# A change to a kernel

A Trainium2 kernel in Tile. Each change is traced through the code before it is run; then its result is given, and at the end why.

## The inputs

From the reference program:

~~~python
D_MODEL = 2048
BATCH = 1
SEQ = 256
DEPTH = 2
EPS = 1e-5
RWKV_HEAD = 64
RWKV_HEADS = D_MODEL // 2 // RWKV_HEAD
RWKV_DIM = RWKV_HEADS * RWKV_HEAD
DECAY_LORA = 64
ICLR_LORA = 64
GATE_LORA = 128
RWKV_LN_EPS = 64e-5
RWKV_PROJ = 3 * RWKV_DIM + DECAY_LORA + ICLR_LORA + GATE_LORA
RWKV_SPLITS = [RWKV_DIM, 2 * RWKV_DIM, 3 * RWKV_DIM, 3 * RWKV_DIM + DECAY_LORA,
               3 * RWKV_DIM + DECAY_LORA + ICLR_LORA]
GDN_HEAD = 128
GDN_HEADS = D_MODEL // 2 // GDN_HEAD
GDN_DIM = GDN_HEADS * GDN_HEAD
GDN_CONV = 4
GDN_CHUNK = 64
GDN_PROJ = 4 * GDN_DIM + 2 * GDN_HEADS
MIX_DIM = RWKV_DIM + GDN_DIM
PROJ_EVEN = RWKV_PROJ + GDN_PROJ
SSM_DINNER = 2 * D_MODEL
SSM_HEAD = 64
SSM_HEADS = SSM_DINNER // SSM_HEAD
SSM_GROUPS = 8
SSM_STATE = 128
SSM_CONV = 4
SSM_CHUNK = 128
SSM_CONV_DIM = SSM_DINNER + 2 * SSM_GROUPS * SSM_STATE
SSM_PROJ = SSM_DINNER + SSM_CONV_DIM + SSM_HEADS
FFN_HIDDEN = ((8 * D_MODEL + 767) // 768) * 256
~~~

The reference program's inputs, by name, type and shape:

~~~text
x: float32 [1, 256, 2048]
c: float32 [1, 2048]
ada_mix_w: float32 [2, 2048, 6144]
ada_mix_b: float32 [2, 6144]
ada_ffn_w: float32 [2, 2048, 6144]
ada_ffn_b: float32 [2, 6144]
hg_w_in: float32 [1, 2048, 7440]
hg_w_out: float32 [1, 2048, 2048]
rwkv_mu: float32 [1, 3328]
rwkv_w0: float32 [1, 1024]
rwkv_w2: float32 [1, 64, 1024]
rwkv_a0: float32 [1, 1024]
rwkv_a2: float32 [1, 64, 1024]
rwkv_g2: float32 [1, 128, 1024]
rwkv_k_k: float32 [1, 1024]
rwkv_k_a: float32 [1, 1024]
rwkv_r_k: float32 [1, 16, 64]
rwkv_ln_w: float32 [1, 1024]
rwkv_ln_b: float32 [1, 1024]
gdn_conv_w: float32 [1, 4, 3072]
gdn_a_log: float32 [1, 8]
gdn_dt_bias: float32 [1, 8]
gdn_norm_w: float32 [1, 128]
ssm_w_in: float32 [1, 2048, 10304]
ssm_conv_w: float32 [1, 4, 6144]
ssm_conv_b: float32 [1, 6144]
ssm_dt_bias: float32 [1, 64]
ssm_a_log: float32 [1, 64]
ssm_d: float32 [1, 64]
ssm_norm_w: float32 [1, 4096]
ssm_w_out: float32 [1, 4096, 2048]
ffn_w1: float32 [2, 2048, 5632]
ffn_w3: float32 [2, 2048, 5632]
ffn_w2: float32 [2, 5632, 2048]
final_norm_w: float32 [2048]
~~~

## The kernel

This version passes the check below. Parts that the changes do not touch are left out, as marked.

~~~python
import math
from contextlib import ExitStack
import numpy as np
import concourse.bass as bass
import concourse.tile as tile
from concourse import mybir
from concourse._compat import with_exitstack
F32 = mybir.dt.float32
F32R = mybir.dt.float32r
AF = mybir.ActivationFunctionType
ALU = mybir.AluOpType
AX = mybir.AxisListType
PSUM = bass.MemoryType.PSUM
DRAM = bass.MemoryType.DRAM
P = 128
T = 256
KT = 16
NH = 44
NHH = 22
EPS = 1e-5
KAPPA = -0.5 * math.exp(-0.5)
_COLS = [
# ... lines 23 to 26 left out
COL = {}
_n = 0
for _k, _w in _COLS:
    COL[_k] = _n
    _n += _w
NPRM = _n
_ROWS = [("gal", 8), ("gdt", 8), ("sal", 64), ("sdt", 64)]
ROW = {}
_n = 0
for _k, _w in _ROWS:
    ROW[_k] = _n
    _n += _w
NROW = _n
_CST = [("ident", 128), ("tri", 128), ("gmask", 384), ("lvl", 64 * 3), ("id16", 256),
        ("blk2", 64), ("ones", 128), ("smask", 258)]
CST = {}
_n = 0
for _k, _w in _CST:
    CST[_k] = _n
    _n += _w
NCST = _n
LEVELS = (16, 32, 64)
RAW = 3
HALF = 3
FLIGHT = 3
AHEAD = 0.0
BACKLOG = 2500.0
def _constants():
    c = np.zeros((P, NCST), np.float32)
    i = np.arange(P)
    c[:, CST["ident"]:CST["ident"] + P] = np.eye(P)
    tri = (i[:, None] <= i[None, :]).astype(np.float32)
    c[:, CST["tri"]:CST["tri"] + P] = tri
    strict = (i[:, None] < i[None, :]).astype(np.float32)
    c[:, CST["gmask"]:CST["gmask"] + 384] = np.concatenate([tri, strict, tri], 1)
    for n, b in enumerate(LEVELS):
        cols = [j for j in range(P) if (j // b) % 2 == 0]
        m = np.zeros((P, 64), np.float32)
        for q, j in enumerate(cols):
            m[:, q] = (i // b == j // b + 1)
        c[:, CST["lvl"] + 64 * n:CST["lvl"] + 64 * (n + 1)] = m
    c[:, CST["id16"]:CST["id16"] + 256] = np.eye(16, dtype=np.float32).reshape(1, 256)
    c[:64, CST["blk2"]] = 1.0
    c[64:, CST["blk2"] + 1] = 1.0
    c[:, CST["ones"]:CST["ones"] + P] = 1.0
    sm = np.ones((P, 258), np.float32)
    sm[:, 0] = 0.0
    sm[:, 129] = 0.0
    c[:, CST["smask"]:CST["smask"] + 258] = sm
    return c
def _tiles(w, cols=None):
    k, n = w.shape
    return np.ascontiguousarray(
        w.reshape(k // P, P, n // P, P).transpose(2, 1, 0, 3))
def _percol(v):
    v = np.asarray(v)
    return np.ascontiguousarray(v.reshape(-1, P).T)
def prepare(i):
# ... lines 85 to 112 left out
    for j in range(8):
        for q in range(3):
            order.append(w[:, 1024 * q + P * j:1024 * q + P * (j + 1)])
    for j in range(8):
        for q in range(3):
            o = 3328 + 1024 * q + P * j
            order.append(w[:, o:o + P])
    order.append(w[:, 3328 + 3072:3328 + 4096])
    d["hgin"] = _tiles(np.concatenate(order, 1))
    d["hgout"] = _tiles(i["hg_w_out"][0])
    w = i["ssm_w_in"][0]
    zz = w[:, :4096].reshape(-1, 8, 512)
    xx = w[:, 4096:8192].reshape(-1, 8, 512)
    bb = w[:, 8192:9216].reshape(-1, 8, 128)
    cc = w[:, 9216:10240].reshape(-1, 8, 128)
    order = [w[:, 10240:], np.zeros((2048, 64), np.float32)]
    for g in range(8):
        order += [bb[:, g], cc[:, g], xx[:, g]]
        if g >= 1:
            order.append(zz[:, g - 1])
    order.append(zz[:, 7])
    d["ssin"] = _tiles(np.concatenate(order, 1))
    so = _tiles(i["ssm_w_out"][0])
    d["ssout"] = np.ascontiguousarray(
        so.reshape(16, P, 2, 16, P).transpose(2, 0, 1, 3, 4))
    w13 = [np.stack([_tiles(i["ffn_w1"][l]), _tiles(i["ffn_w3"][l])], 1) for l in range(2)]
    d["w13"] = np.stack(w13)
    w2 = [_tiles(i["ffn_w2"][l]).reshape(16, P, 2, 2, 11, P).transpose(2, 0, 3, 1, 4, 5)
          for l in range(2)]
    d["w2"] = np.ascontiguousarray(np.stack(w2))
    return d
class Clock:
    SEM = 140.0
    def __init__(self):
        self.free, self.wr, self.rd, self.alias, self.mark, self.dma = {}, {}, {}, {}, 0.0, 0.0
        self.last = {}
    def at(self, eng):
        return self.free.get(eng, 0.0)
    @staticmethod
    def n(x):
        r = 1
        for _, k in list(x.ap)[1:]:
            r *= k
        return r
    def keys(self, x):
        b = getattr(x, "bass_ap", None)
        if b is None:
            return []
        q = b.tensor
        name = self.alias.get(q.name, q.name)
        ap = list(b.ap)
        if not name.startswith(("h", "y", "x", "t", "g", "R", "M")) or len(ap) < 2:
            return [name]
        f = 1
        for k in list(q.shape)[1:]:
            f *= k
        o = b.offset % f
        e = o + sum((k - 1) * st for st, k in ap[1:])
        return [(name, z) for z in range(o // 256, e // 256 + 1)]
    def cost(self, i, name):
        e = i.engine
        o = i.outs[0]
        n = max(self.n(x) for x in list(i.outs) + list(i.ins) if getattr(x, "ap", None))
        t = mybir.EngineType
        if e == t.PE:
            nn, m = self.n(o), self.n(i.ins[1])
            if name == "transpose":
                return 109.0
            if i.ins[0].dtype == F32R:
                return max(107.0, 0.425 * nn)
            return max(430.0 if nn < 60 and m > 64 else 214.0 if m > 64 else 121.0, 1.68 * nn)
        if e == t.DVE:
            ps = any(getattr(getattr(x, "bass_ap", None), "tensor", None) is not None
                     and x.bass_ap.tensor.name.startswith("bank") for x in list(i.outs) + list(i.ins))
            if name in ("tensor_scalar", "tensor_copy") and not ps:
                return 65.0 + 0.53 * n
            return (130.0 if name == "scalar_tensor_tensor" else 70.0) + 1.05 * n
        if e == t.Activation:
            return 95.0 + 0.83 * n
        if e == t.Pool:
            return 500.0 if n <= 16 else 120.0 + (4.0 if name == "tensor_scalar" else 2.4) * n
        return 60.0
    def issue(self, i, name):
        e = i.engine
        t = self.at(e)
        dma = "DMA" in type(i).__name__
        for x in i.ins:
            for k in self.keys(x):
                w = self.wr.get(k)
                if w is not None:
                    t = max(t, w[0] + (0.0 if w[1] == e else self.SEM))
        for x in i.outs:
            for k in self.keys(x):
                for d in (self.wr, self.rd):
                    w = d.get(k)
                    if w is not None:
                        t = max(t, w[0] + (0.0 if w[1] == e else self.SEM))
        if dma:
            self.free[e] = t + 470.0
            by = 4 * max(self.n(x) * list(x.ap)[0][1] for x in (i.outs[0], i.ins[0]))
            self.dma = max(self.dma, t + 1300.0) + by / 360.0
            end = self.dma + 950.0
            e = "dma"
        else:
            end = t + self.cost(i, name)
            self.free[e] = end
        for x in i.ins:
            for k in self.keys(x):
                self.rd[k] = max(self.rd.get(k, (0.0, e)), (end, e), key=lambda q: q[0])
        for x in i.outs:
            for k in self.keys(x):
                self.wr[k] = (end, e)
        self.mark = max(self.mark, end)
class Ordered:
    def __init__(self, tc, eng, clock):
        self._tc, self._eng, self._clock = tc, eng, clock
        self._last = clock.last
    def __getattr__(self, name):
        f = getattr(self._eng, name)
        def call(*a, **k):
            n = len(self._tc.nc.cur_bb.bb.instructions)
            r = f(*a, **k)
            for i in self._tc.nc.cur_bb.bb.instructions[n:]:
                p = self._last.get(i.engine)
                if p is not None:
                    self._tc.add_manual_dep(
                        i, p, mybir.DependencyInfo(mybir.DependencyClass.NoSync,
                                                   mybir.DependencyReason.DATA),
                        reason="program order")
                self._last[i.engine] = i.name
# ... lines 243 to 246 left out
    def __init__(self, gen, main, after):
        self.gen, self.main, self.after = gen, main, after
        self.ready, self.done, self.wait = 0.0, False, None
@with_exitstack
def trunk(ctx: ExitStack, tc: tile.TileContext, I, out):
    nc = tc.nc
    clock = Clock()
    V, S, G, PE, SP = (Ordered(tc, e, clock) for e in (nc.vector, nc.scalar, nc.gpsimd, nc.tensor, nc.sync))
    pool = lambda name, bufs=1, **k: ctx.enter_context(tc.tile_pool(name=name, bufs=bufs, **k))
    cp = pool("cp")
    wp = pool("wp")
    mp = pool("mp")
# ... lines 259 to 262 left out
    ET = mybir.EngineType
    def nm(s):
        uid[0] += 1
        return f"{s}_{uid[0]}"
    def mm(out_, lhsT, rhs, start, stop):
        PE.matmul(out_, lhsT, rhs, start=start, stop=stop)
    def tp(out_, in_):
        k = in_.shape[0]
        PE.transpose(out_, in_, ident[0:k, 0:k])
    banks = [pp_.tile([P, 512], F32, name=f"bank{q}") for q in range(8)]
    bname = [b.name if hasattr(b, 'name') else b.tensor.name for b in banks]
    busy = set()
    mine = [[]]
    def bank(keep=False):
        q = min((q for q in range(8) if q not in busy),
                key=lambda q: max(d.get(bname[q], (0.0,))[0] for d in (clock.wr, clock.rd)))
        busy.add(q)
        if not keep:
            mine[-1].append(q)
        return banks[q]
    def release(t):
        busy.discard(next(q for q in range(8) if banks[q] is t))
    def step(c):
        mine.append([])
        m, clock.mark = clock.mark, 0.0
        try:
            c.wait = next(c.gen)
        except StopIteration:
            c.done = True
            chains.remove(c)
        c.ready = max(clock.mark, c.ready)
        clock.mark = m
        busy.difference_update(mine.pop())
    def blocked(c):
        return any(not a.done for a in c.after) or (c.wait is not None and not c.wait())
    def run():
        again = True
        while again:
            again = False
            pe = clock.at(ET.PE)
            for c in list(chains):
                if blocked(c) or c.ready > pe + AHEAD:
                    continue
                if max(clock.at(ET.DVE), clock.at(ET.Activation)) > pe + BACKLOG:
                    return
                step(c)
                again = True
                break
    def spawn(gen, main=False, after=()):
        c = Chain(gen, main, list(after))
        c.ready = clock.at(ET.PE)
        chains.append(c)
        return c
    def force(stop):
        while not stop():
            step(min((c for c in chains if not blocked(c)), key=lambda c: c.ready))
    def start(gen, after=()):
        room(FLIGHT - 1)
        c = spawn(gen, True, after)
        run()
        return c
    def room(n):
        force(lambda: sum(c.main for c in chains) <= n)
    def drain():
        force(lambda: not chains)
    x_in = tc.tile_pool(name="xin", bufs=1, side="right", reuse_waits="tile")
    x0 = x_in.__enter__().tile([P, KT, T], F32, name="xin")
    cst = cp.tile([P, NCST], F32, name="cst")
    prm = cp.tile([P, NPRM], F32, name="prm")
    rows = cp.tile([P, NROW], F32, name="rows")
    silc = cp.tile([P, 2048], F32, name="silc")
    SP.dma_start(silc, I["crow"].to_broadcast([P, 2048]))
    S.dma_start(x0, I["xT"])
    S.dma_start(cst, I["cst"])
    S.dma_start(prm, I["prm"])
    S.dma_start(rows, I["rows"].to_broadcast([P, NROW]))
    S.activation(silc, silc, AF.Silu)
    hhi = cp.tile([P, KT, T], F32R, name="hhi")
    hlo = cp.tile([P, KT, T], F32R, name="hlo")
    h2 = (hhi, hlo)
    def K(name, n=None):
        w = dict(_CST)[name] if n is None else n
        return cst[:, CST[name]:CST[name] + w]
    ident, tri = K("ident"), K("tri")
    ones1 = K("ones", 64)
    def prc(name, j=0, n=1):
        return prm[:, COL[name] + j:COL[name] + j + n]
    def rowc(name):
        o = ROW[name]
        return rows[:, o:o + dict(_ROWS)[name]]
    half_neg = cp.tile([P, 32], F32, name="half_neg")
    G.memset(half_neg, -0.5)
    half_pos = cp.tile([P, 32], F32, name="half_pos")
    G.memset(half_pos, 0.5)
    mod = cp.tile([P, 4, 48], F32, name="mod")
    seq = []
    def plan(weights, adas):
        a, n = list(adas), len(weights)
        per, c = len(a) / max(n, 1), 0.0
        for w in weights:
            seq.append(("w",) + w)
            c += per
            while a and c >= 1.0:
                seq.append(("a",) + a.pop(0))
                c -= 1.0
        seq.extend(("a",) + q for q in a)
    ada_of = lambda l, qs: [(l, q, n) for q in qs for n in range(16)]
    KA, KM = 12, 5
    w_in0 = [(I["hgin"][n], KT) for n in range(59)]
    w_out0 = [(I["hgout"][m, :, 0:KA], KA) for m in range(KM)]
    w_out0 += [(I["hgout"][m, :, KA:KT], KT - KA) for m in range(KM)]
    w_out0 += [(I["hgout"][m], KT) for m in range(KM, 16)]
    w_in1 = [(I["ssin"][n], KT) for n in range(81)]
    w_out1 = [(I["ssout"][h, m], KT) for h in range(2) for m in range(16)]
    def w_ffn(li):
        r = []
        for half in range(2):
            r += [(I["w13"][li, NHH * half + j, q], KT) for j in range(NHH) for q in range(2)]
            r += [(I["w2"][li, half, m, q], 11) for m in range(16) for q in range(2)]
        return r
    plan([], ada_of(0, (1, 0)))
    plan(w_in0 + w_out0, ada_of(0, (2,)) + ada_of(1, (1, 0)))
    plan(w_ffn(0), ada_of(1, (2,)) + ada_of(2, (1, 0, 2)))
    plan(w_in1 + w_out1, ada_of(3, (1, 0)))
    plan(w_ffn(1)[:44], ada_of(3, (2,)))
    plan(w_ffn(1)[44:], [])
    st = {"raw": 0, "item": 0, "off": 0}
    raws, halves = {}, []
    after_ada = {}
    def issue_raw():
        while st["raw"] < len(seq) and st["raw"] < st["item"] + RAW:
            it = seq[st["raw"]]
            raw = wp.tile([P, 2048], F32, tag="raw", name=nm("raw"), bufs=RAW)
            if it[0] == "w":
                SP.dma_start(raw[:, :it[2] * P], it[1])
            else:
                SP.dma_start(raw, I["ada"][it[1], 16 * it[2] + it[3]])
            raws[st["raw"]] = raw
            st["raw"] += 1
    def ada_row(raw, l, q, n):
        pt = cp.tile([P, 2], F32, tag="adap", name=nm("adap"), bufs=4)
        for e in range(2):
            es = slice(1024 * e, 1024 * (e + 1))
            V.tensor_tensor_reduce(raw[:, es], raw[:, es], silc[:, es], 1.0, 0.0, ALU.mult, ALU.add,
                                   pt[:, e:e + 1])
        m = mod[:, l, 16 * q + n:16 * q + n + 1]
        V.scalar_tensor_tensor(m, pt[:, 0:1], prc("adab", 48 * l + 16 * q + n), pt[:, 1:2],
                               ALU.add, ALU.add)
        if q == 1:
            V.tensor_scalar(m, m, 1.0, None, ALU.add)
        if (l, q, n) in after_ada:
            after_ada.pop((l, q, n))()
    def split_next():
        while st["item"] < len(seq):
            issue_raw()
            i = st["item"]
            it, raw = seq[i], raws[i]
            if it[0] == "a":
                ada_row(raw, *it[1:])
                raws.pop(i)
                st["item"] += 1
                continue
            n = min(8, it[2] - st["off"])
            a, b = st["off"] * P, (st["off"] + n) * P
            hi = wp.tile([P, 1024], F32R, tag="whi", name=nm("whi"), bufs=HALF)
            lo = wp.tile([P, 1024], F32R, tag="wlo", name=nm("wlo"), bufs=HALF)
            S.activation(hi[:, :b - a], raw[:, a:b], AF.Copy)
            V.tensor_tensor(lo[:, :b - a], raw[:, a:b], hi[:, :b - a].bitcast(F32), ALU.subtract)
            halves.append((hi, lo, n))
            st["off"] += n
            if st["off"] == it[2]:
                st["off"] = 0
                st["item"] += 1
                raws.pop(i)
            issue_raw()
            return
    def prefetch():
        while len(halves) < HALF - 1 and st["item"] < len(seq):
            split_next()
    def lin_tile(ps, act, kts, first=True, last=True):
        ahi, alo = act
        kts = list(kts)
        done = 0
        while done < len(kts):
            if not halves:
                split_next()
            hi, lo, n = halves.pop(0)
            prefetch()
            for i in range(n):
                kt = kts[done + i]
                wh = hi[:, i * P:(i + 1) * P]
                a, z = first and done + i == 0, last and done + i == len(kts) - 1
                PE.matmul(ps, wh, ahi[:, kt, :], start=a, stop=False)
                PE.matmul(ps, wh, alo[:, kt, :], start=False, stop=False)
                PE.matmul(ps, lo[:, i * P:(i + 1) * P], ahi[:, kt, :], start=False, stop=z)
                if i % 2 == 1:
                    run()
            done += n
    def split(hi, lo, src):
        S.activation(hi, src, AF.Copy)
        V.tensor_tensor(lo, src, hi.bitcast(F32), ALU.subtract)
    def rpow(o, ps, n, scale, eps, expo=half_neg):
        t = mp.tile([P, 32], F32, tag="rpow", name=nm("rpow"), bufs=4)
        V.tensor_scalar(t[:, :n], ps, scale, eps, ALU.mult, ALU.add)
        G.tensor_tensor(o, t[:, :n], expo[:, :n], ALU.pow)
    def bcast_tok(rb, rst):
        for n in range(2):
            mm(rb[:, n * P:(n + 1) * P], rst[:, n:n + 1].to_broadcast([P, P]), ident, True, True)
    sqa = {}
    def sq_add(src, kt):
        sq = mp.tile([P, T], F32, tag="sq", name=nm("sq"), bufs=2)
        S.activation(sq, src, AF.Square)
        if kt == 0:
            sqa["a"] = cp.tile([P, T], F32, tag="sqacc", name=nm("sqacc"), bufs=1)
            V.tensor_copy(sqa["a"], sq)
        else:
            V.tensor_tensor(sqa["a"], sqa["a"], sq, ALU.add)
    def rstd_x():
        ps = bank(True)
        for n in range(2):
            mm(ps[:, 64 * n:64 * n + 64], sqa["a"][:, n * P:(n + 1) * P], ones1, True, True)
        r = cp.tile([P, 2], F32, tag="rstd", name=nm("rstd"), bufs=2)
        rpow(r, ps[:, 0:128:64], 2, 1.0 / 2048, EPS)
        release(ps)
        rb = bank(True)
        bcast_tok(rb, r)
        return rb
    def scaled(l, t, x, kt):
        G.tensor_scalar(t[:, kt, :], x[:, kt, :], mod[:, l, 16 + kt:17 + kt], None, ALU.mult)
    def shifted(l, u, kt):
        sh = mod[:, l, kt:kt + 1]
        S.activation(hhi[:, kt, :], u, AF.Identity, bias=sh)
        V.scalar_tensor_tensor(hlo[:, kt, :], u, sh, hhi[:, kt, :].bitcast(F32), ALU.add, ALU.subtract)
    def norm_mod(l, t):
        rb = rstd_x()
        for kt in range(KT):
            V.tensor_tensor(t[:, kt, :], t[:, kt, :], rb[:, :T], ALU.mult)
            shifted(l, t[:, kt, :], kt)
        release(rb)
    def out_tile(l, m, ps, x, nxt=None):
        V.scalar_tensor_tensor(x[:, m, :], ps[:, 0:T], mod[:, l, 32 + m:33 + m], x[:, m, :],
                               ALU.mult, ALU.add)
        release(ps)
        if nxt is not None:
            sq_add(x[:, m, :], m)
            if nxt[0] < 4:
                scaled(nxt[0], nxt[1], x, m)
    def ffn(l, x, t):
        with tc.tile_pool(name=f"ffn{l}", bufs=1, reuse_waits="tile") as fp:
            ghi = fp.tile([P, NHH, T], F32R, name=f"ghi{l}")
            glo = fp.tile([P, NHH, T], F32R, name=f"glo{l}")
            for half in range(2):
                for jj in range(NHH):
                    ps = bank(True)
                    for q in range(2):
                        lin_tile(ps[:, q * T:(q + 1) * T], h2, range(KT))
                    s = fp.tile([P, T], F32, tag="fs", name=nm("fs"), bufs=2)
                    g = fp.tile([P, T], F32, tag="fg", name=nm("fg"), bufs=2)
                    S.activation(s, ps[:, 0:T], AF.Silu)
                    V.tensor_tensor(g, s, ps[:, T:2 * T], ALU.mult)
                    release(ps)
                    split(ghi[:, jj, :], glo[:, jj, :], g)
                for m in range(16):
                    ps = bank(True)
                    for q in range(2):
                        lin_tile(ps[:, 0:T], (ghi, glo), range(11 * q, 11 * q + 11), q == 0, q == 1)
                    out_tile(l, m, ps, x, (l + 1, t) if half == 1 else None)
    WB = [11]
    def work(mx, n=T):
        return mx.tile([P, 260], F32, tag="w", name=nm("w"), bufs=WB[0])[:, :n]
    def keeper(mx, two, three=()):
        def t(s, n=T):
            if s in two:
                return mx.tile([P, 512], F32, tag="d", name=nm("d" + s), bufs=7)[:, :n]
            if n <= 16:
                return mx.tile([P, 16], F32, tag="s" + s, name=nm("s" + s), bufs=4)[:, :n]
            return work(mx, n)
        return t
    ring, lane = [0], []
    MS = P * P + P
    scrA = [dr.tile([4 * MS], F32, name=f"scrA{q}") for q in range(FLIGHT)]
    scrU = [dr.tile([4 * MS], F32, name=f"scrU{q}") for q in range(FLIGHT)]
    def diag(q):
        return q.rearrange("(l r) -> l r", r=MS // 8)[:, 0:16 * P].rearrange(
            "l (s c) -> l s c", c=P)[:, :, 0:16]
    def flat(q):
        return q.rearrange("(m r) -> m r", m=4)[:, 0:P * P].rearrange("m (p c) -> p m c", p=P)
    m3 = lambda q: q.rearrange("p (m c) -> p m c", m=4)
    def tri_inverse(zt, ip, nAT, res):
        U = ip.tile([P, 512], F32, tag="U", name=nm("U"), bufs=FLIGHT)
        Tm = ip.tile([P, 512], F32, tag="Tm", name=nm("Tm"), bufs=2)
        res.append(U)
        r = ring[0] % FLIGHT
        ring[0] += 1
        yield
        SP.dma_start(flat(scrA[r]), m3(nAT))
        yield lambda: not lane
        lane.append(1)
        L = ip.tile([32, 256], F32, tag="La", name=nm("La"), bufs=1)
        W = ip.tile([32, 256], F32, tag="Wa", name=nm("Wa"), bufs=1)
        X = ip.tile([32, 256], F32, tag="Xa", name=nm("Xa"), bufs=1)
# ... lines 564 to 566 left out
        for s_ in range(15):
            sh = [32, s_ + 1, 15 - s_]
            G.tensor_tensor(x3[:, 0:s_ + 1, s_ + 1:], w3[:, 0:s_ + 1, s_:s_ + 1].to_broadcast(sh),
                            l3[:, s_:s_ + 1, s_ + 1:].to_broadcast(sh), ALU.mult)
            G.tensor_tensor(w3[:, 0:s_ + 1, s_ + 1:], w3[:, 0:s_ + 1, s_ + 1:],
                            x3[:, 0:s_ + 1, s_ + 1:], ALU.add)
            yield
        yield
        SP.dma_start(diag(scrU[r]), w3)
        lane.pop()
        yield
        SP.dma_start(m3(U), flat(scrU[r]))
# ... lines 579 to 581 left out
        for n, b in enumerate(LEVELS):
            ev = lambda t: t.rearrange("p (q e b) -> p q e b", e=2, b=b)[:, :, 0, :]
            od = lambda t: t.rearrange("p (q e b) -> p q e b", e=2, b=b)[:, :, 1, :]
            cm = lambda t: t.rearrange("p (q b) -> p q b", b=b)
            ps = bank()
            for m in range(4):
                mm(cm(ps[:, 64 * m:64 * m + 64]), nAT[:, P * m:P * m + P], ev(Tm[:, P * m:P * m + P]),
                   True, True)
            Z = zt[n]
            lm = cst[:, CST["lvl"] + 64 * n:CST["lvl"] + 64 * (n + 1)].rearrange("p (q b) -> p q b", b=b)
            m4 = lambda t: t.rearrange("p (m q) b -> p m q b", m=4)
            lm = lm.unsqueeze(1).to_broadcast([P, 4, 64 // b, b])
            V.tensor_tensor(m4(ev(Z)), m4(cm(ps[:, 0:256])), lm, ALU.mult)
# ... lines 595 to 609 left out
    def softplus(o, v, n, sp):
        t = lambda s: work(sp, n)
        a, e, s, q, p = t("a"), t("e"), t("s"), t("q"), t("p")
        V.scalar_tensor_tensor(a, v, -1.0, v, ALU.mult, ALU.max)
        S.activation(e, a, AF.Exp, scale=-1.0)
        V.tensor_scalar(s, e, 2.0, None, ALU.add)
# ... lines 616 to 623 left out
        V.tensor_scalar(p, p, 2.0, None, ALU.mult)
        V.scalar_tensor_tensor(o, v, 0.0, p, ALU.max, ALU.add)
    pads = {}
    def pad_tiles(mx, name, shape, n, zero):
        pads[name] = [[mx.tile(shape, F32, name=f"{name}{q}") for q in range(n)], 0]
        for q in pads[name][0]:
            G.memset(zero(q), 0.0)
    def pad(name):
        p = pads[name]
        p[1] += 1
        return p[0][p[1] % len(p[0])]
    def conv_silu(mx, ps, items):
        tl = []
        for o, src, w, bias in items:
            c, y = pad("pad"), work(mx)
            S.activation(c[:, 3:], src, AF.Copy)
            if bias is None:
                S.activation(y, src, AF.Copy, scale=w[3])
            else:
                S.activation(y, src, AF.Identity, scale=w[3], bias=bias)
            tl.append((c, y))
        release(ps)
        yield
# ... lines 647 to 651 left out
        for (o, src, w, bias), (c, y) in zip(items, tl):
            th.append(work(mx))
            S.activation(th[-1], y, AF.Tanh, scale=0.5)
        yield
        for (o, src, w, bias), (c, y), z in zip(items, tl, th):
            V.scalar_tensor_tensor(o, z, 1.0, y, ALU.add, ALU.mult)
    def taps(wname, i, n):
        return [prc(wname, q * n + i) for q in range(4)]
    def tok_proj(n, mx):
        ps = bank(True)
        lin_tile(ps[:, 0:T], h2, range(KT))
        f = work(mx)
        S.activation(f[0:n, :], ps[0:n, 0:T], AF.Copy)
        release(ps)
        return f
    def tok_major(f, n):
        o = bank()
        for c in range(2):
            tp(o[:, c * n:(c + 1) * n], f[0:n, c * P:(c + 1) * P])
        return o
    n2 = lambda q: q.rearrange("p (n t) -> p n t", n=2)
    xg = {}
    def open_x(name, src=None):
        xg[name] = tc.tile_pool(name=name, bufs=1, side="right", reuse_waits="tile")
        x = xg[name].__enter__().tile([P, KT, T], F32, name=name)
        if src is not None:
            SP.dma_start(x, src)
        return x
    def close_x(name):
        xg[name].__exit__(None, None, None)
    def layer0():
        with tc.tile_pool(name="y0", bufs=1, reuse_waits="tile") as yp:
            ymix = yp.tile([P, KT, T], F32, name="ymix0")
            with tc.tile_pool(name="mi0", bufs=1, reuse_waits="tile") as ip, \
                    tc.tile_pool(name="mx0", bufs=1, reuse_waits="tile") as mx:
                need = mixer0(ymix, mx, ip)
                force(lambda: all(c.done for c in need))
                for kt in range(KA):
                    split(hhi[:, kt, :], hlo[:, kt, :], ymix[:, kt, :])
# ... lines 691 to 698 left out
            for m in range(16):
                if m < KM:
                    ps = pss[m]
                    lin_tile(ps[:, 0:T], h2, range(KA, KT), False, True)
                else:
                    ps = bank(True)
                    lin_tile(ps[:, 0:T], h2, range(KT))
                out_tile(0, m, ps, x, (1, t))
        return x, t
    def mixer0(ymix, mx, ip):
        zt = []
        for b in LEVELS:
            z = ip.tile([P, 512], F32, name=f"z0_{b}")
            G.memset(z, 0.0)
            zt.append(z)
        for q in range(FLIGHT):
            SP.dma_start(flat(scrU[q]), m3(zt[0]))
            for z in (scrU[q], scrA[q]):
                SP.dma_start(z.rearrange("(m r) -> m r", m=4)[:, P * P:], zt[0][0:4, 0:P])
        pad_tiles(mx, "pad", [P, T + 3], 4, lambda q: q[:, 0:3])
        pad_tiles(mx, "thw", [P, 258], 2, lambda q: n2(q)[:, :, 0:1])
        pad_tiles(mx, "S0", [P, P], FLIGHT, lambda q: q)
        pre = mx.tile([P, 26 + 16 + 8], F32, name="pre0")
        omu, hw0, ha0, hka = pre[:, :26], pre[:, 26:34], pre[:, 34:42], pre[:, 42:50]
# ... lines 723 to 726 left out
        oka = mx.tile([P, 8], F32, name="oka")
        V.tensor_scalar(oka, prc("ka", 0, 8), -0.5, 1.0, ALU.mult, ALU.add)
        def lin(ps):
            lin_tile(ps, h2, range(KT))
        def shift(o, ps, muc):
            t = pad("pad")[:, 2:]
            S.activation(t[:, 1:], ps, AF.Copy, scale=prc("mu", muc))
            V.scalar_tensor_tensor(o, ps, omu[:, muc:muc + 1], t[:, 0:T], ALU.mult, ALU.add)
        g0 = {"done": set(), "gate": set()}
        gates = spawn(gdn_gates(mx, tok_proj(16, mx), g0))
        ps = bank(True)
        lin(ps[:, 0:T])
        lin(ps[:, T:2 * T])
        la = mx.tile([P, T], F32, name="la")
        lg = mx.tile([P, T], F32, name="lg")
        low = spawn(low_rank(ps, shift, la, lg))
        need = []
        for j in range(8):
            lora = mx.tile([P, 3, P], F32, tag="lora", name=nm("lora"), bufs=FLIGHT + 1)
# ... lines 746 to 750 left out
            lin(ps2[:, 0:T])
            need.append(start(rwkv_pair(j, ps, ps2, shift, la, lg, lora, (hw0, ha0, hka, oka), mx, ip, zt,
                                        ymix), [low]))
        for j in range(4):
            room(FLIGHT - 1)
            big = mx.tile([P, 2, 3, T], F32, tag="big", name=nm("gqkv"), bufs=FLIGHT)
            cv = [gates]
            for i in range(2):
# ... lines 759 to 762 left out
                lin(ps[:, T:2 * T])
                cv.append(spawn(conv_silu(mx, ps, [
                    (q[:, 0, :], ps[:, T:2 * T], taps("gcw", 8 + h, 24), None),
                    (q[:, 1, :], ps[:, 0:T], taps("gcw", h, 24), None)])))
                ps2 = bank(True)
                lin(ps2[:, 0:T])
                cv.append(spawn(conv_silu(mx, ps2, [
                    (q[:, 2, :], ps2[:, 0:T], taps("gcw", 16 + h, 24), None)])))
            c = start(gdn_pair(j, big, g0, mx, ip, zt, ymix), cv)
            if 8 + 2 * j < KA:
                need.append(c)
        for j in range(4):
            ps = bank(True)
            for i in range(2):
                lin(ps[:, i * T:(i + 1) * T])
            c = spawn(z_gate(j, ps, g0, mx, ymix))
            if 8 + 2 * j < KA:
                need.append(c)
        return need
    def low_rank(ps, shift, la, lg):
        shift(la, ps[:, 0:T], 24)
        shift(lg, ps[:, T:2 * T], 25)
        release(ps)
        yield
        S.activation(la[0:64, :], la[0:64, :], AF.Tanh)
        S.activation(lg, lg, AF.Tanh, scale=0.5)
        V.tensor_scalar(lg, lg, 0.5, 0.5, ALU.mult, ALU.add)
    def z_gate(j, ps, g0, mx, ymix):
# ... lines 791 to 794 left out
        for i in range(2):
            h = 2 * j + i
            y = ymix[:, 8 + h, :]
            z = th[i] if h in g0["done"] else y
            V.scalar_tensor_tensor(z, th[i], 1.0, ps[:, i * T:(i + 1) * T], ALU.add, ALU.mult)
            if h in g0["done"]:
                V.tensor_tensor(y, y, z, ALU.mult)
            else:
                g0["gate"].add(h)
        release(ps)
    def rwkv_pair(j, ps, ps2, shift, la, lg, lora, hp, mx, ip, zt, ymix):
        hw0, ha0, hka, oka = hp
        t = keeper(mx, ("AQ", "tok"))
        jc = slice(j, j + 1)
        r, k, v = t("r"), t("k"), t("v")
        shift(r, ps[:, 0:T], j)
# ... lines 811 to 830 left out
        E = t("E", 258)
        E3 = n2(E)
        S.activation(E, cc, AF.Exp, scale=KAPPA)
# ... lines 834 to 839 left out
        AQ = t("AQ", 512)
# ... lines 841 to 845 left out
        S.activation(sq, k, AF.Square, scale=prc("kk", j))
# ... lines 847 to 857 left out
        for n in range(2):
            ns = slice(n * P, (n + 1) * P)
            mm(ps_s[:, 64 * n:64 * n + 64], sq[:, ns], K("blk2"), True, True)
            mm(ps_s[:, 128 + 64 * n:192 + 64 * n], rk[:, ns], K("blk2"), True, True)
# ... lines 862 to 869 left out
        tok = t("tok", 512)
        S.activation(tok, ps_t, AF.Copy)
        yield
        nAT = ip.tile([P, 512], F32, tag="nAT", name=nm("nAT"), bufs=FLIGHT)
        GM = mx.tile([P, 2, 3, T], F32, tag="big", name=nm("GM"), bufs=FLIGHT)
        GM = GM.rearrange("p a b t -> p (a b t)").rearrange("p (m c) -> p m c", m=4)
        for n in range(2):
            for h in range(2):
                hs = slice(64 * h, 64 * h + 64)
                ns = slice(n * P, (n + 1) * P)
                ps = bank()
                mm(ps[:, 0:256], B[hs, ns], AQ[hs, n * 256:(n + 1) * 256], True, True)
                mm(ps[:, 256:512], Kt[hs, ns], AQ[hs, n * 256:(n + 1) * 256], True, True)
                m = 2 * n + h
                S.activation(nAT[:, m * P:(m + 1) * P], ps[:, 0:P], AF.Copy, scale=nrn[:, m:m + 1])
                V.tensor_tensor(GM[:, m, :], ps[:, P:512], K("gmask"), ALU.mult)
                yield
        res = []
        yield from tri_inverse(zt, ip, nAT, res)
        U = res[0]
        S0 = pad("S0")
        ps_y = bank(True)
        for n in range(2):
            ns = slice(n * P, (n + 1) * P)
            pr = bank()[:, 0:P]
            if n == 1:
                mm(pr, AQ4[:, 1, 0, :], S0, True, False)
            for h in range(2):
                hs = slice(64 * h, 64 * h + 64)
                mm(pr[:, hs], GM[:, 2 * n + h, P:2 * P], tok[:, n * P + 64 * h:n * P + 64 * h + 64],
                   n == 0, n == 0 or h == 1)
            R, SA = t("R", P), t("SA", P)
            S.activation(R, pr, AF.Copy)
            yield
            pu = bank()[:, 0:P]
# ... lines 905 to 907 left out
            for h in range(2):
                m = 2 * n + h
                S.activation(SA[:, 64 * h:64 * h + 64], pu[:, 64 * h:64 * h + 64], AF.Copy,
                             scale=nrn[:, m:m + 1])
            yield
            if n == 0:
# ... lines 914 to 916 left out
                for h in range(2):
                    hs = slice(64 * h, 64 * h + 64)
                    S.activation(S0[hs, hs], pst[hs, hs], AF.Copy, scale=f[hs, 1:2])
            py = ps_y[:, ns]
            if n == 1:
                mm(py, AQ4[:, 1, 1, :], S0, True, False)
            for h in range(2):
                m = 2 * n + h
                o = py[:, 64 * h:64 * h + 64]
                sl = slice(n * P + 64 * h, n * P + 64 * h + 64)
                mm(o, GM[:, m, 2 * P:3 * P], tok[:, sl], n == 0, False)
                mm(o, GM[:, m, 0:P], SA[:, 64 * h:64 * h + 64], False, n == 0 or h == 1)
            if n == 0:
                yield
        y, yc, ysq, bv = t("y"), t("yc"), t("ysq"), t("bv")
        h4 = lambda q: q.rearrange("p (m e) -> p m e", m=4)
        V.tensor_tensor(h4(bv), h4(tok[:, 0:T]), bon.unsqueeze(2).to_broadcast([P, 4, 64]), ALU.mult)
        S.activation(y, ps_y[:, 0:T], AF.Copy)
        release(ps_y)
        st_ = t("st", 12)
        V.tensor_reduce(st_[:, 0:4], h4(y), AX.X, ALU.add)
        V.tensor_scalar(st_[:, 0:4], st_[:, 0:4], 1.0 / 64, None, ALU.mult)
# ... lines 939 to 956 left out
    def gdn_gates(mx, fm, g0):
        t = lambda s, n=16: mx.tile([P, n], F32, name="gg" + s)
        ps = tok_major(fm, 16)
# ... lines 960 to 981 left out
        scr = dr.tile([16, P], F32, name="gscr")
# ... lines 983 to 993 left out
    def gdn_pair(j, big, g0, mx, ip, zt, ymix):
        beta, ngcc, egc, negc, wse, scr = g0["g"]
        t = keeper(mx, ("sq", "R", "QK", "kt"))
        nAT = ip.tile([P, 512], F32, tag="nAT", name=nm("nAT"), bufs=FLIGHT)
        R, QK, kt = t("R", 512), t("QK", 512), t("kt", 256)
        st_ = []
        for i in range(2):
# ... lines 1001 to 1003 left out
            E = t("E")
# ... lines 1005 to 1033 left out
            for n in range(2):
                ns = slice(n * P, (n + 1) * P)
                mm(ps[:, n * 256:(n + 1) * 256], k[:, ns], kqv[:, 0:2, ns], True, True)
            p4 = ps.rearrange("p (n a t) -> p n a t", n=2, a=2)
# ... lines 1038 to 1046 left out
            for n in range(2):
                S.activation(R[:, i * T + n * P:i * T + (n + 1) * P], ps_t[:, n * P:(n + 1) * P], AF.Copy,
                             scale=ivk[:, n:n + 1])
            S.activation(kt[:, i * P:(i + 1) * P], ps_t[:, 256:384], AF.Copy)
            st_.append((h, k, q, s))
            yield
        res = []
        yield from tri_inverse(zt, ip, nAT, res)
        U = res[0]
        vs = []
        for i in range(2):
# ... lines 1058 to 1061 left out
            mm(pu[:, 0:P], U[:, 2 * i * P:(2 * i + 1) * P], R[:, i * T:i * T + P], True, True)
            S.activation(w[:, 0:P], pu[:, 0:P], AF.Copy, scale=brk[:, 0:1])
            V.tensor_scalar(ws, w[:, 0:P], wse[:, h:h + 1], None, ALU.mult)
            vs.append([w, ws])
        yield
        for i in range(2):
            S1 = t("S1", P)
            pst = bank()
            mm(pst[:, 0:P], kt[:, i * P:(i + 1) * P], vs[i][1], True, True)
            S.activation(S1, pst[:, 0:P], AF.Copy)
            vs[i].append(S1)
        yield
        for i in range(2):
# ... lines 1075 to 1081 left out
            V.scalar_tensor_tensor(R[:, i * T + P:(i + 1) * T], pp[:, 0:P], negc[:, 8 + h:9 + h],
                                   R[:, i * T + P:(i + 1) * T], ALU.mult, ALU.add)
            S.activation(p2, pp[:, P:T], AF.Copy, scale=egc[:, 8 + h:9 + h])
            S.activation(o[:, 0:P], pp[:, T:T + P], AF.Copy)
            vs[i] += [o, p2]
        yield
        for i in range(2):
# ... lines 1089 to 1091 left out
            mm(pu[:, 0:P], U[:, (2 * i + 1) * P:(2 * i + 2) * P], R[:, i * T + P:(i + 1) * T], True, True)
            S.activation(w[:, P:T], pu[:, 0:P], AF.Copy, scale=brk[:, 1:2])
        yield
        for i in range(2):
# ... lines 1096 to 1101 left out
        for i in range(2):
# ... lines 1103 to 1105 left out
            S.activation(osq, o, AF.Square)
            z = t("st", 12)
            V.tensor_reduce(z[:, 0:2], n2(osq), AX.X, ALU.add)
            V.tensor_tensor(z[:, 2:4], alp, alp, ALU.mult)
# ... lines 1110 to 1131 left out
    def layer1(x):
        with tc.tile_pool(name="y1", bufs=1, reuse_waits="tile") as yp:
            ymix = yp.tile([P, 32, T], F32, name="ymix1")
            with tc.tile_pool(name="mx1", bufs=1, reuse_waits="tile") as mx:
# ... lines 1136 to 1144 left out
            with tc.tile_pool(name="yo1", bufs=1, reuse_waits="tile") as fp:
                yhi = fp.tile([P, KT, T], F32R, name="yhi1")
                ylo = fp.tile([P, KT, T], F32R, name="ylo1")
# ... lines 1148 to 1154 left out
    def mixer1(ymix, mx):
        WB[0] = 10
        pad_tiles(mx, "pad", [P, T + 3], 3, lambda q: q[:, 0:3])
        t1 = lambda s, n: mx.tile([P, n], F32, name="s1" + s)
        pre = [t1(s, n) for s, n in (("hdt", 128), ("nac", 128), ("wsd", 64))]
        scr = dr.tile([P, P], F32, name="sscr")
        prev = spawn(ssd_steps(mx, tok_proj(64, mx), pre, scr))
        t = lambda s, n=T, b=1, tag=None: mx.tile([P, n], F32, tag="m" + (tag or s), name=nm("m" + s), bufs=b)
        def gate(g):
            yg = [ymix[:, 4 * g + i, :] for i in range(4)]
            acc = t("gsa", b=2)
            cs = [ssd[g]]
            for i2 in range(2):
                ps = bank(True)
                for i in range(2):
                    lin_tile(ps[:, i * T:(i + 1) * T], h2, range(KT))
                cs.append(spawn(gate_part(ps, yg[2 * i2:2 * i2 + 2], acc, i2), after=cs))
            ends.append(spawn(gate_end(g, yg, acc), after=cs[1:]))
# ... lines 1173 to 1188 left out
        def gate_end(g, yg, acc):
            pst = bank()
            for n in range(2):
                mm(pst[:, 64 * n:64 * n + 64], acc[:, n * P:(n + 1) * P], ones1, True, True)
            r = t("gr", 2, 2)
            rpow(r, pst[:, 0:128:64], 2, 1.0 / 512, 4 * EPS)
            yield
            rb = bank()
            bcast_tok(rb, r)
            for i in range(4):
                V.scalar_tensor_tensor(yg[i], yg[i], prc("snw", 4 * g + i), rb[:, 0:T],
                                       ALU.mult, ALU.mult)
# ... lines 1201 to 1224 left out
        ps = tok_major(fm, 64)
# ... lines 1226 to 1247 left out
    def softplus_row(o, u, mx):
        softplus(o, u, 128, mx)
    def ssd_group(g, bT, cT, xs, pre, t, ymix):
# ... lines 1251 to 1253 left out
        M = t("ar", 2048, 1)
# ... lines 1255 to 1274 left out
        ps = bank()
# ... lines 1276 to 1295 left out
        S.activation(state, pst, AF.Copy, scale=0.5)
# ... lines 1297 to 1329 left out
    for kt in range(KT):
# ... lines 1331 to 1333 left out
    def first(kt):
        def f():
            scaled(0, t0, x0, kt)
            V.tensor_tensor(t0[:, kt, :], t0[:, kt, :], rb0[:, :T], ALU.mult)
        return f
    for kt in range(KT):
        after_ada[(0, 1, kt)] = first(kt)
        after_ada[(0, 0, kt)] = (lambda kt: lambda: shifted(0, t0[:, kt, :], kt))(kt)
# ... lines 1342 to 1358 left out
    for kt in range(KT):
        o = mp.tile([P, T], F32, tag="fin", name=nm("fin"), bufs=2)
# ... lines 1361 to 1363 left out
def kernel(**inputs):
    import concourse.bacc as bacc
    from concourse.bass_utils import run_bass_kernel_spmd
    d = prepare(inputs)
    nc = bacc.Bacc("TRN2", target_bir_lowering=False, num_devices=1)
    aps = {k: nc.dram_tensor("in_" + k, v.shape, F32, kind="ExternalInput").ap() for k, v in d.items()}
    out = nc.dram_tensor("out_0", (P, KT, T), F32, kind="ExternalOutput").ap()
    with tile.TileContext(nc) as tc:
        trunk(tc, aps, out)
    r = run_bass_kernel_spmd(nc, [{"in_" + k: v for k, v in d.items()}], core_ids=[0])
    y = r.results[0]["out_0"]
    return np.ascontiguousarray(y.transpose(1, 0, 2).reshape(2048, T).T)[None]
~~~

## The check

Each version is built for the chip and then run in the instruction-level simulator with its race detector on. The run must end, and the outputs must be finite and agree with the reference within bounds. A version can fail by a data race, a semaphore race, a deadlock, NaN or inf, wrong values, a read of memory that it has not written, or a refusal by the build. The simulator fills memory that was never written with NaN and refuses most reads of bytes that still belong to an earlier tile. Tile gives a tile its slot at its first write; tiles of one tag take their slots in the order in which the code first writes them, while other ready work may be reordered; a deadlock over slots is found when the kernel is built. The race detector takes semaphore waits and drains, with what follows from them, as order. Queue order serves between TensorE's matmuls and transposes, except in the row-tile case below; on another engine it does not order a compute instruction's write after an earlier compute instruction's read, whatever the distance. It also counts as data races, when nothing orders them, two engines on one PSUM bank and 32-partition quadrant, reads included; two matmuls from different row tiles of one tiling mode into one bank and quadrant; and two Pool instructions in which different Q7 cores both read or both write the same 16 partitions, the cores being counted from each operand's start partition. A wait on an engine's compute instruction covers its earlier compute instructions. Most reads of SBUF or PSUM bytes last written under another tensor's name are refused, padding included.

## Change 1, to the kernel above

~~~diff
--- before.py
+++ after.py
@@ -49,7 +49,7 @@
 RAW = 3
 HALF = 3
 FLIGHT = 3
-AHEAD = 0.0
+AHEAD = 200.0
 BACKLOG = 2500.0
 def _constants():
     c = np.zeros((P, NCST), np.float32)
@@ -142,7 +142,14 @@
     d["w2"] = np.ascontiguousarray(np.stack(w2))
     return d
 class Clock:
-    SEM = 140.0
+    @staticmethod
+    def lag(a, b):
+        t = mybir.EngineType
+        if a == b:
+            return 0.0 if a == t.PE else 120.0
+        if b == t.PE:
+            return 260.0
+        return 200.0 if a == t.PE else 150.0
     def __init__(self):
         self.free, self.wr, self.rd, self.alias, self.mark, self.dma = {}, {}, {}, {}, 0.0, 0.0
         self.last = {}
@@ -200,13 +207,13 @@
             for k in self.keys(x):
                 w = self.wr.get(k)
                 if w is not None:
-                    t = max(t, w[0] + (0.0 if w[1] == e else self.SEM))
+                    t = max(t, w[0] + self.lag(w[1], e))
         for x in i.outs:
             for k in self.keys(x):
                 for d in (self.wr, self.rd):
                     w = d.get(k)
                     if w is not None:
-                        t = max(t, w[0] + (0.0 if w[1] == e else self.SEM))
+                        t = max(t, w[0] + self.lag(w[1], e))
         if dma:
             self.free[e] = t + 470.0
             by = 4 * max(self.n(x) * list(x.ap)[0][1] for x in (i.outs[0], i.ins[0]))
@@ -382,15 +389,16 @@
         return r
     plan([], ada_of(0, (1, 0)))
     plan(w_in0 + w_out0, ada_of(0, (2,)) + ada_of(1, (1, 0)))
-    plan(w_ffn(0), ada_of(1, (2,)) + ada_of(2, (1, 0, 2)))
-    plan(w_in1 + w_out1, ada_of(3, (1, 0)))
+    plan(w_ffn(0), ada_of(1, (2,)) + ada_of(2, (1, 0, 2)) + ada_of(3, (1, 0)))
+    plan(w_in1 + w_out1, [])
     plan(w_ffn(1)[:44], ada_of(3, (2,)))
     plan(w_ffn(1)[44:], [])
-    st = {"raw": 0, "item": 0, "off": 0}
-    raws, halves = {}, []
+    st = {"raw": 0, "item": 0, "off": 0, "freed": 0}
+    raws, halves, late = {}, [], []
+    SLOW = {(0, 2), (1, 0), (1, 1)}
     after_ada = {}
     def issue_raw():
-        while st["raw"] < len(seq) and st["raw"] < st["item"] + RAW:
+        while st["raw"] < len(seq) and st["raw"] - st["freed"] < RAW:
             it = seq[st["raw"]]
             raw = wp.tile([P, 2048], F32, tag="raw", name=nm("raw"), bufs=RAW)
             if it[0] == "w":
@@ -405,23 +413,43 @@
             es = slice(1024 * e, 1024 * (e + 1))
             V.tensor_tensor_reduce(raw[:, es], raw[:, es], silc[:, es], 1.0, 0.0, ALU.mult, ALU.add,
                                    pt[:, e:e + 1])
+        ada_sum(pt, l, q, n)
+    def ada_slow(raw, l, q, n):
+        pt = cp.tile([P, 2], F32, tag="adap", name=nm("adap"), bufs=4)
+        for e in range(2):
+            es = slice(1024 * e, 1024 * (e + 1))
+            G.tensor_tensor(raw[:, es], raw[:, es], silc[:, es], ALU.mult)
+            yield
+            S.activation(raw[:, es], raw[:, es], AF.Copy, accum_out=pt[:, e:e + 1])
+        free_raw()
+        yield
+        ada_sum(pt, l, q, n)
+    def ada_sum(pt, l, q, n):
         m = mod[:, l, 16 * q + n:16 * q + n + 1]
         V.scalar_tensor_tensor(m, pt[:, 0:1], prc("adab", 48 * l + 16 * q + n), pt[:, 1:2],
                                ALU.add, ALU.add)
         if q == 1:
             V.tensor_scalar(m, m, 1.0, None, ALU.add)
-        if (l, q, n) in after_ada:
-            after_ada.pop((l, q, n))()
     def split_next():
         while st["item"] < len(seq):
             issue_raw()
             i = st["item"]
+            force(lambda: st["raw"] > i)
             it, raw = seq[i], raws[i]
             if it[0] == "a":
-                ada_row(raw, *it[1:])
                 raws.pop(i)
                 st["item"] += 1
+                if it[1:3] in SLOW:
+                    spawn(ada_slow(raw, *it[1:]))
+                else:
+                    ada_row(raw, *it[1:])
+                    free_raw()
+                    late.append(it[1:])
+                    if len(late) > 1 and late[-2] in after_ada:
+                        after_ada.pop(late[-2])()
                 continue
+            if late and late[-1] in after_ada:
+                after_ada.pop(late[-1])()
             n = min(8, it[2] - st["off"])
             a, b = st["off"] * P, (st["off"] + n) * P
             hi = wp.tile([P, 1024], F32R, tag="whi", name=nm("whi"), bufs=HALF)
@@ -434,8 +462,11 @@
                 st["off"] = 0
                 st["item"] += 1
                 raws.pop(i)
-            issue_raw()
+                free_raw()
             return
+    def free_raw():
+        st["freed"] += 1
+        issue_raw()
     def prefetch():
         while len(halves) < HALF - 1 and st["item"] < len(seq):
             split_next()
~~~

### Trace

1. Hunks in order.
   - `AHEAD` goes from 0.0 to 200.0. `SEM` becomes `lag(a, b)`. Both alter only the order in which generator steps are traced.
   - `plan`: the 32 items of `ada_of(3, (1, 0))` move from layer 1's weights to the first FFN's.
   - `st["freed"]`, `late` and `SLOW = {(0, 2), (1, 0), (1, 1)}` are new. `issue_raw` is now bounded by `st["raw"] - st["freed"] < RAW` (tag "raw", 3 slots).
   - `ada_slow` is new: Pool multiply, ScalarE copy with `accum_out`, tags "raw" and "adap" (4 slots), run as a spawned chain. `ada_sum` writes one column of `mod`.
   - `split_next` forces `st["raw"] > i`, spawns slow items, and delays the `after_ada` callbacks by one item.
   - `free_raw` increments `freed` and issues the next loads.

2. Clock. `lag` takes the writer's engine tag and the current one, and the tag may be the string "dma". `b == t.PE` and `a == t.PE` compare false for the string, leaving 150.0. `issue` calls `self.lag`, a staticmethod, so the call is legal. No hardware dependency comes from these numbers, but they decide when `run()` steps a chain.

3. Raw slots. First trip: `freed` = 0, so raws 0, 1 and 2 are issued. Item 0 is ada (0,1,0), which is not in `SLOW`: `ada_row`, then `free_raw` gives `freed` = 1 and raw 3 is issued. For a weight of 16 k-tiles, two halves are split and `free_raw` follows the second. For a slow item, `free_raw` comes after the second ScalarE copy, the last access to raw. Could the fourth load be traced while three tiles still have accesses to come? No: `raw - freed < 3` counts exactly the tiles with accesses outstanding, so the new tile has a slot whose accessors all precede it in the trace, even when tiles finish out of order.

4. Can `force(lambda: st["raw"] > i)` find no chain? If `raw == i`, then three earlier raws are unfreed. Those before `i` have been split or handed to `ada_slow`, so three slow chains exist, with no `after` and no wait. `min` therefore has a candidate. `free_raw` does not step anything, so there is no re-entry into a running generator.

5. Callbacks. Items 0..15 are (0,1,n) and 16..31 are (0,0,n). After item 1, `late[-2]` is (0,1,0), so `first(0)` runs with its column written. After item 16, `first(15)` runs. After item 17, the `shifted` callback for kt = 0 runs, after `first(0)`. The last, (0,0,15), is fired by `if late and late[-1] in after_ada` before the first weight split. Every callback follows its `ada_sum`.

6. Operands of `ada_slow`. The Pool multiply has both inputs and output in SBUF, [128, 1024] float32, in place at the same start partition. The ScalarE copy is in SBUF and writes `pt[:, e:e + 1]`; both columns are written before `ada_sum` reads them. The accumulator output sums along the free dimension, as the Trainium skill's ScalarE activation tables page states. Operand legality closes here.

7. "adap" slots. A slow pt lives from the first copy to `ada_sum`. At most three chains hold raws, and a chain past `free_raw` needs one more step. Slow items arrive 0.6 per weight, so five live pts would need several final steps postponed together. `BACKLOG` could postpone them, but no printed line forces it. This stays a small residual risk.

8. Who writes `mod` before each read? `ada_row` wrote it synchronously inside `split_next`; `ada_slow` writes it in its fourth step. The plan has 59 + 5 + 5 + 11 = 80 weights and 48 adas, so 0.6 each. (0,2,15), the 16th, comes after weight 27; (1,1,15), the 32nd, after weight 54. Both are read in `out_tile(0, ...)` after weight 59. The raw bound forces their copies long before, and `run()` is called many times after. These are comfortable.

9. (1,0,n) are adas 33..48. The 47th, (1,0,14), follows weight 79; the 48th, (1,0,15), follows weight 80, the last output weight. If the float sum falls short, `seq.extend` puts it in the same place. Its reader is `shifted(1, t, 15)` in `norm_mod(1, t)`, through `sh = mod[:, l, kt:kt + 1]`.

10. When is that chain spawned? The last `lin_tile` pops weight 80's first half, leaving one; `prefetch` calls `split_next`, which meets the ada, spawns it, and splits the first half of FFN weight 0. PE work left is 16 k-tiles × 3 matmuls × 109 ns = 5.2 us. The chain needs a Pool multiply of 120 + 2.4·1024 = 2578 ns, a second of 2578 ns, then 150 + 945 ns for the last copy: ready for `ada_sum` at about 6250 ns at the earliest, without the Pool work of ada 47 and `scaled` at 1144 ns. `run()` requires `c.ready <= pe + 200`, and its last call is near 5.2 us. The fourth step is not taken there.

11. Does the raw bound force it? After the spawn only FFN weight 0 is split before `norm_mod`. Its raw and the ada's fit in three slots, so the `force` in `split_next` has no need to finish the chain. Even forcing a free stops before `ada_sum`.

12. Does anything else finish it? `layer0`'s printed tail goes from the last `out_tile` to `return x, t`. `norm_mod` and `rstd_x` call neither `run` nor `force`. The caller's lines between the callback registration and the final loop are left out; a `drain()` there would close this. With synchronous `ada_row` none was needed for `mod`. That line cannot be seen.

13. Consequence without a drain: the ScalarE `Identity` with `bias=sh` is traced before the vector write of column 15. Tile orders the later write after the read, so no race appears. `mod` has no memset, so the column holds NaN fill. `hhi[:, 15, :]` becomes NaN and the FFN matmuls spread it to everything.

14. Other moved adas. (1,2) comes first in the FFN plan at 96/152 per weight: all 16 by weight 26, read after weight 44, synchronous. (3,1) and (3,0) are earlier than before. (3,2) ends by weight 44 of the last FFN, before its first `out_tile`. All closed.

15. Weighing. Slots, callbacks and operands hold. The strongest fault is the unforced final step of ada (1,0,15), which the model's own timings leave undone at `norm_mod(1)`. Only an unseen drain saves it. The forecast is NaN reaching the outputs, with a pass possible if the omitted caller drains the chains.

Verdict before the run: it produces NaN or inf (chance of passing: 38 in 100).

### Result

The version read memory that it had not written, or went out of bounds.

~~~text
RuntimeError: Attempt to read data for sbuf tensor mod_97 (id: 15) accessed memory that's uninitialized
~~~

## Trying a fix

Steps 9 to 13 found it: `mod_97` is the tile `mod`, which has no memset; id 15 names the tensor, no column. A repair must trace `ada_sum` before each reader of its column; `scaled` and `out_tile` read slow columns too, so all three readers get it.

~~~diff
--- before.py
+++ after.py
@@ -397,4 +397,9 @@
     raws, halves, late = {}, [], []
     SLOW = {(0, 2), (1, 0), (1, 1)}
+    slow = {}
+    def settle(l, q, n):
+        c = slow.pop((l, q, n), None)
+        while c is not None and not c.done:
+            step(c)
     after_ada = {}
     def issue_raw():
@@ -441,5 +446,5 @@
                 st["item"] += 1
                 if it[1:3] in SLOW:
-                    spawn(ada_slow(raw, *it[1:]))
+                    slow[it[1:]] = spawn(ada_slow(raw, *it[1:]))
                 else:
                     ada_row(raw, *it[1:])
@@ -520,6 +525,8 @@
         return rb
     def scaled(l, t, x, kt):
+        settle(l, 1, kt)
         G.tensor_scalar(t[:, kt, :], x[:, kt, :], mod[:, l, 16 + kt:17 + kt], None, ALU.mult)
     def shifted(l, u, kt):
+        settle(l, 0, kt)
         sh = mod[:, l, kt:kt + 1]
         S.activation(hhi[:, kt, :], u, AF.Identity, bias=sh)
@@ -532,4 +539,5 @@
         release(rb)
     def out_tile(l, m, ps, x, nxt=None):
+        settle(l, 2, m)
         V.scalar_tensor_tensor(x[:, m, :], ps[:, 0:T], mod[:, l, 32 + m:33 + m], x[:, m, :],
                                ALU.mult, ALU.add)
~~~

Each slow chain is kept under its `(l, q, n)` and stepped to its end before its column is read, so no read of `mod` precedes its write. Only that chain is stepped, and it takes no PSUM bank. The failing version already built, so its "raw" and "adap" slots held up to the first added step. The remaining risks are a fault hidden behind the NaN read, and the altered order of later chains. Chance of passing: 84 in 100.

The patched version passed the check.

The pass confirms that completing a column's slow chain before its reader is enough, and the patched version was not run on a chip. It cures the fault and keeps the deferral; it steps a chain early only where a reader arrives before that chain has ended. The run does not show which column was read unwritten, nor whether the calls in `scaled` and `out_tile` were needed, since the three were tested together.

## Why change 1 failed

Two rules decide: Tile keeps the traced order between a read and a later write, so a read traced first meets memory never written; and the check refuses such a read. In the kernel before the change, `ada_row` wrote the column inside `split_next`, before any reader was traced.

A chip would be harmed too (not run): the code would use leftover SBUF bytes in place of that column of `mod`.

The trace in hindsight. The fault was foreseen, its outcome was not: the run was refused at the read, before any NaN could reach an output. Steps 9 to 11 lead to it for column (1,0,15), and their 80 weights, 0.6 adas each and 5.2 us recount correctly. The 6250 ns of step 10 is only a lower bound. `keys` gives a "raw" tile one key for the whole tile, so in the `Clock` the second Pool multiply also waits for the first ScalarE copy. The chain is then ready for `ada_sum` at about 7500 ns, which strengthens the conclusion.

Step 13 is false in "`hhi[:, 15, :]` becomes NaN and the FFN matmuls spread it to everything": the checker stops the read of `sh` itself. Step 15 repeats it with "NaN reaching the outputs". Step 1 is too narrow in "Both alter only the order in which generator steps are traced": `bank()` picks the PSUM bank by the `Clock` times, so `lag` can change that choice too; nothing in the result points to it. Step 2 is false in "leaving 150.0" where the current engine is PE: only `a` can be the string "dma", and `b == t.PE` is tested first, so a PE instruction after a DMA gets 260.0. This too changes the modelled times, and through them at most the traced order and the choice of bank.

Step 12 rested on left-out lines; the result settles its doubt, since no unseen `drain()` saved the read. Step 7's "adap" slot doubt concerns code that the patched version keeps, and that version passed.

To carry over. When a write that was traced at once moves into a deferred generator step, find for each reader the line that forces that step first, checking the last item before a phase change. If none exists, the read can be traced before the write; where the bytes were never written, expect the refused read before any NaN spreads.
